# A change to a kernel

A Trainium2 kernel in Tile. Each change is traced through the code before it is run; then its result is given, and at the end why.

## The inputs

From the reference program:

~~~python
D_MODEL = 1024
BATCH = 1
SEQ = 1024
DEPTH = 1
CHUNK = 64
N_MEM = 256
GDN_HEAD_DIM = 128
GDN_WIDTH = D_MODEL
GDN_HEADS = GDN_WIDTH // GDN_HEAD_DIM
CONV_WIDTH = 4
GLA_HEADS = 4
GLA_KEY_WIDTH = D_MODEL // 2
GLA_VAL_WIDTH = D_MODEL
GLA_KEY_DIM = GLA_KEY_WIDTH // GLA_HEADS
GLA_VAL_DIM = GLA_VAL_WIDTH // GLA_HEADS
GLA_GATE_RANK = 16
GLA_GATE_TAU = 16.0
XATTN_HEADS = 4
XATTN_HEAD_DIM = D_MODEL // XATTN_HEADS
D_FF = 4 * D_MODEL
NORM_EPS = 1e-6
IN_SIZES = (GDN_WIDTH, GDN_WIDTH, GDN_WIDTH, GDN_WIDTH, GDN_HEADS, GDN_HEADS,
            GLA_KEY_WIDTH, GLA_KEY_WIDTH, GLA_VAL_WIDTH, GLA_VAL_WIDTH, GLA_GATE_RANK,
            D_MODEL, D_MODEL)
IN_WIDTH = 4 * GDN_WIDTH + 2 * GDN_HEADS + 2 * GLA_KEY_WIDTH + 2 * GLA_VAL_WIDTH + GLA_GATE_RANK + 2 * D_MODEL
kernel_name = "hybrid_gdn_gla_gated_merge_xattn_sqrelu"
_drawn_inputs = setup_inputs
def setup_inputs(seed: int = 0) -> dict:
    key = jax.random.key(seed)
    ks = iter(jax.random.split(key, 32))
    nrm = lambda shape, scale: jax.random.normal(next(ks), shape, jnp.float32) * scale
    gain = lambda n: 1.0 + nrm((DEPTH, n), 0.02)
    a_log = jnp.log(jax.random.uniform(next(ks), (DEPTH, GDN_HEADS), jnp.float32, 1.0, 16.0))
    dt = jnp.exp(jax.random.uniform(next(ks), (DEPTH, GDN_HEADS), jnp.float32, np.log(1e-3), np.log(1e-1)))
    dt_bias = dt + jnp.log(-jnp.expm1(-dt))
    return {
        "x": nrm((BATCH, SEQ, D_MODEL), 1.0),
        "mem": nrm((BATCH, N_MEM, D_MODEL), 1.0),
        "norm_mix_g": gain(D_MODEL),
        "w_in": nrm((DEPTH, D_MODEL, IN_WIDTH), D_MODEL ** -0.5),
        "gdn_conv_w": nrm((DEPTH, CONV_WIDTH, 3 * GDN_WIDTH), CONV_WIDTH ** -0.5),
        "gdn_a_log": a_log,
        "gdn_dt_bias": dt_bias,
        "gdn_norm_g": gain(GDN_HEAD_DIM),
        "gla_w_gate2": nrm((DEPTH, GLA_GATE_RANK, GLA_KEY_WIDTH), GLA_GATE_RANK ** -0.5),
        "gla_b_gate": nrm((DEPTH, GLA_KEY_WIDTH), 0.1),
        "gla_norm_g": gain(GLA_VAL_DIM),
        "w_branch_gdn": nrm((DEPTH, GDN_WIDTH, D_MODEL), GDN_WIDTH ** -0.5),
        "w_branch_gla": nrm((DEPTH, GLA_VAL_WIDTH, D_MODEL), GLA_VAL_WIDTH ** -0.5),
        "w_out": nrm((DEPTH, D_MODEL, D_MODEL), D_MODEL ** -0.5),
        "norm_xattn_g": gain(D_MODEL),
        "norm_mem_g": gain(D_MODEL),
        "xattn_wq": nrm((DEPTH, D_MODEL, D_MODEL), D_MODEL ** -0.5),
        "xattn_wk": nrm((DEPTH, D_MODEL, D_MODEL), D_MODEL ** -0.5),
        "xattn_wv": nrm((DEPTH, D_MODEL, D_MODEL), D_MODEL ** -0.5),
        "xattn_wo": nrm((DEPTH, D_MODEL, D_MODEL), D_MODEL ** -0.5),
        "norm_mlp_g": gain(D_MODEL),
        "mlp_w1": nrm((DEPTH, D_MODEL, D_FF), D_MODEL ** -0.5),
        "mlp_w2": nrm((DEPTH, D_FF, D_MODEL), D_FF ** -0.5),
        "norm_final_g": 1.0 + nrm((D_MODEL,), 0.02),
    }
def setup_inputs(seed=0):
    import zlib
    import numpy as np
    out = dict(_drawn_inputs(seed))
    spreads = {}
    factors = {'norm_mix_g': 3.325,
     'gdn_norm_g': 8.0,
     'gla_b_gate': 3.995,
     'gla_norm_g': 8.0,
     'norm_xattn_g': 8.0,
     'norm_mem_g': 8.0,
     'norm_mlp_g': 14.066,
     'norm_final_g': 8.426}
    for name, (base, spread) in spreads.items():
        noise = np.random.default_rng([zlib.crc32(name.encode()), seed]).standard_normal(out[name].shape)
        drawn = base * np.exp(spread * noise) if base else spread * noise
        out[name] = __import__('jax').numpy.asarray(drawn.astype(out[name].dtype))
    for name, factor in factors.items():
        out[name] = (out[name] * factor).astype(out[name].dtype)
    return out
~~~

## The kernel

This version passes the check below. Parts that the changes do not touch are left out, as marked.

~~~python
from collections import deque
from contextlib import ExitStack
import numpy as np
import concourse.bass as bass
import concourse.tile as tile
from concourse import mybir
from concourse.masks import make_identity
F32 = mybir.dt.float32
F32R = mybir.dt.float32r
AF = mybir.ActivationFunctionType
ALU = mybir.AluOpType
AX = mybir.AxisListType
MUL, ADD, SUB = ALU.mult, ALU.add, ALU.subtract
P = 128
D = 1024
T = 1024
NB = 8
MEM = 256
GH = 8
LH = 4
XH = 4
EPS = 1e-6
HALF = 512
NEG = -1.0e30
URGENT = 4000
NFILL = 5
EARLY = 2
def c3(t):
    return t.rearrange("p (c t) -> p c t", t=P)
def bcol(t, n):
    return t.rearrange("p (c t) -> p c t", t=1).broadcast_to([P, t.shape[1], n])
class Layer:
    def __init__(self, ctx, tc, a):
        self.ctx, self.tc, self.nc, self.a = ctx, tc, tc.nc, a
        self.n = 0
        self.dense = deque()
    def name(self, s):
        self.n += 1
        return f"{s}_{self.n}"
    def pool(self, ctx, name, side, bufs=1):
        return ctx.enter_context(self.tc.tile_pool(name=name, bufs=bufs, side=side, reuse_waits="tile"))
    def til(self, pool, shape, tag, dt=F32, bufs=None):
        kw = {} if bufs is None else {"bufs": bufs}
        return pool.tile(list(shape), dt, tag=tag, name=self.name(tag), **kw)
    def psd(self):
        return self.ps.tile([P, HALF], F32, tag="d", name=self.name("pd"), bufs=4)
    def pss(self):
        return self.ps.tile([P, HALF], F32, tag="s", name=self.name("ps"), bufs=4)
    def urgent(self):
        return self.tc.high_priority(offset=URGENT)
    def push(self, name, gen):
        self.dense.append((name, gen))
    def fill(self, n):
        while n > 0 and self.dense:
            try:
                next(self.dense[0][1])
                n -= 1
            except StopIteration:
                self.dense.popleft()
    def until(self, name):
        while any(k == name for k, _ in self.dense):
            self.fill(1)
    def drain(self):
        while self.dense:
            self.fill(1)
    def mm3(self, out, pairs):
        nc = self.nc
        n = len(pairs)
        for i, ((lh, ll), (rh, rl)) in enumerate(pairs):
            nc.tensor.matmul(out, lh, rh, start=(i == 0), stop=False)
            yield
            nc.tensor.matmul(out, lh, rl, start=False, stop=False)
            yield
            nc.tensor.matmul(out, ll, rh, start=False, stop=(i == n - 1))
            yield
    def all3(self, out, pairs):
        for _ in self.mm3(out, pairs):
            pass
    def pairs_fm(self, w, c0, act, half, m=P, ks=range(NB)):
        hi, lo = act[half]
        return [((w[0][:, k, c0:c0 + m], w[1][:, k, c0:c0 + m]), (hi[:, k, :], lo[:, k, :])) for k in ks]
    def pairs_tm(self, act, tb, w, ks=range(NB)):
        hi, lo = act[tb // 4]
        ts = slice((tb % 4) * P, (tb % 4 + 1) * P)
        return [((hi[:, k, ts], lo[:, k, ts]), (w[0][:, k, :], w[1][:, k, :])) for k in ks]
    def g_fm(self, getw, cols, act, evict, m=P):
        w = getw()
        for j, c0 in enumerate(cols):
            for half in range(2):
                pt = self.psd()
                yield from self.mm3(pt[:m], self.pairs_fm(w, c0, act, half, m))
                with self.urgent():
                    evict(j, half, pt)
    def rsqrt(self, pool, v, n):
        nc = self.nc
        y = self.til(pool, [P, 8], "rs_y", bufs=2)[:, :n]
        t = self.til(pool, [P, 8], "rs_t", bufs=2)[:, :n]
        o = self.til(pool, [P, 8], "rs_o", bufs=3)[:, :n]
        nc.gpsimd.tensor_tensor(y, v, self.mhalf[:, :n], ALU.pow)
        nc.vector.tensor_tensor(t, y, y, MUL)
        nc.vector.tensor_tensor(t, t, v, MUL)
        nc.vector.tensor_scalar(t, t, -0.5, 1.5, MUL, ADD)
        nc.vector.tensor_tensor(o, y, t, MUL)
        return o
    def split(self, raw, hi, lo, lo_eng=None):
        nc = self.nc
        nc.scalar.activation(hi, raw, AF.Copy)
        (lo_eng or nc.gpsimd).tensor_tensor(lo, raw, hi.bitcast(F32), SUB)
    def wunit(self, wp, src, shape, lo_eng=None, bufs=2, raws=3):
        nc = self.nc
        with self.urgent():
            hi = self.til(wp, [P] + shape, "whi", F32R, bufs=bufs)
            lo = self.til(wp, [P] + shape, "wlo", F32R, bufs=bufs)
            st = shape[0] // 2
            for i in range(2):
                s = (slice(None), slice(i * st, (i + 1) * st))
                raw = self.til(wp, [P, st] + shape[1:], "raw", bufs=raws)
                nc.sync.dma_start(raw, src[s])
                self.split(raw, hi[s], lo[s], lo_eng)
        return hi, lo
    def transpose4(self, srcs):
        pt = self.pss()
        for i, s in enumerate(srcs):
            self.nc.tensor.transpose(pt[:, i * P:(i + 1) * P], s, self.ident)
        return pt
    def slot(self, name, shape=(2, NB, HALF), dt=F32R):
        pool = self.bp if name[0] == "A" else self.bp2
        return self.til(pool, (P,) + shape, name, dt, bufs=1)
    def act(self, name):
        t = self.slot(name)
        return t[:, 0], t[:, 1]
    def colsum(self, out, src, n):
        for i in range(n):
            self.nc.tensor.matmul(out[:, i:i + 1], src[:, i * P:(i + 1) * P], self.ones, start=True, stop=True)
    def rms_cols(self, pool, acc, n, scale=1.0 / D):
        pt = self.pss()
        self.colsum(pt, acc, n)
        v = self.til(pool, [P, 16], "n_v", bufs=2)[:, :n]
        self.nc.vector.tensor_scalar(v, pt[:, :n], scale, EPS, MUL, ADD)
        return self.rsqrt(pool, v, n)
    def rows_of(self, r, n):
        pt = self.pss()
        for i in range(n):
            self.nc.tensor.matmul(pt[:, i * P:(i + 1) * P], r[:, i:i + 1].broadcast_to([P, P]), self.ident,
                                  start=True, stop=True)
        return pt
    def sumsq_add(self, pool, acc, blk, src, eng, tag, bufs):
        nc = self.nc
        if blk == 0:
            nc.scalar.activation(acc, src, AF.Square)
            return
        q = self.til(pool, [P, HALF], tag, bufs=bufs)[:, :src.shape[1]]
        nc.scalar.activation(q, src, AF.Square)
        eng.tensor_tensor(acc, acc, q, ADD)
    def scaled_split(self, pool, src, g, rb, hi, lo, lo_eng, tag, bufs):
        q = self.til(pool, [P, HALF], tag, bufs=bufs)
        self.nc.vector.scalar_tensor_tensor(q, src, g, rb, MUL, MUL)
        self.split(q, hi, lo, lo_eng)
    def consts(self):
        nc, a = self.nc, self.a
        cp = self.cp = self.pool(self.ctx, "const", "left")
        self.ident = self.til(cp, [P, P], "ident")
        make_identity(self.tc.nc, self.ident)
        self.mhalf = self.til(cp, [P, 16], "mhalf")
        nc.vector.memset(self.mhalf, -0.5)
        self.ones = self.til(cp, [P, 1], "ones")
        nc.vector.memset(self.ones, 1.0)
        cols = self.til(cp, [P, 56], "cols")
        nc.scalar.dma_start(cols, a["cols"])
        self.g_mix, self.g_x = cols[:, 0:8], cols[:, 8:16]
        self.g_mem, self.g_mlp = cols[:, 16:24], cols[:, 24:32]
        self.b_gate, self.g_fin = cols[:, 32:36], cols[:, 48:56]
        self.a_log, self.dt_bias = cols[:, 39:40], cols[:, 40:41]
        gh = self.til(cp, [P, 3], "ghalf")
        nc.vector.tensor_scalar(gh, cols[:, 36:39], 0.5, None, MUL)
        self.g_gdn, self.g_gla = gh[:, 0:1], gh[:, 1:3]
        self.convw = self.til(cp, [P, 24, 4], "convw")
        nc.scalar.dma_start(self.convw, a["convw"])
        self.tm = self.til(cp, [P, NB, 2, GH], "tm")
        self.geg = self.til(cp, [P, NB, GH], "geg")
        self.gneg = self.til(cp, [P, NB, GH], "gneg")
    def phase0(self, wp):
        nc, a = self.nc, self.a
        with ExitStack() as ctx:
            sp = self.pool(ctx, "p0", "right")
            mraw = self.til(sp, [P, NB, MEM], "mraw", bufs=1)
            mT = self.til(sp, [P, 2, NB, MEM], "mT", F32R, bufs=1)
            with self.urgent():
                for i in range(2):
                    nc.scalar.dma_start(mraw[:, 4 * i:4 * i + 4], a["memT"][:, 4 * i:4 * i + 4])
                for k in range(NB):
                    g = self.g_mem[:, k:k + 1]
                    nc.scalar.activation(mT[:, 0, k], mraw[:, k], AF.Copy, scale=g)
                    nc.vector.scalar_tensor_tensor(mT[:, 1, k], mraw[:, k], g, mT[:, 0, k].bitcast(F32), MUL, SUB)
            xs = []
            for half in range(2):
                x = self.til(sp, [P, NB, HALF], "x", bufs=2)
                for k in range(0, NB, 2):
                    nc.scalar.dma_start(x[:, k:k + 2], a["xT"][:, k:k + 2, half * HALF:(half + 1) * HALF])
                xs.append(x)
            def sums(src, w):
                acc = self.til(sp, [P, HALF], "acc", bufs=3)[:, :w]
                for k in range(NB):
                    self.sumsq_add(sp, acc, k, src[:, k], nc.vector if k % 2 else nc.gpsimd, "sq", 2)
                return acc
            kv, rm = {}, []
            def project(which, u):
                if u == 0:
                    kv[which] = self.til(sp, [P, 2, NB, MEM], "kv", F32R, bufs=1)
                dst = kv[which]
                w = self.wunit(wp, a[which][u], [NB, 256], nc.vector)
                for j in range(2):
                    pt = self.psd()
                    js = slice(j * P, (j + 1) * P)
                    yield from self.mm3(pt[:, :MEM], [((w[0][:, k, js], w[1][:, k, js]),
                                                       (mT[:, 0, k], mT[:, 1, k])) for k in range(NB)])
                    o = u * 2 + j
                    with self.urgent():
                        nc.scalar.activation(dst[:, 0, o, :], pt[:, :MEM], AF.Copy)
                        nc.vector.tensor_tensor(dst[:, 1, o, :], pt[:, :MEM], dst[:, 0, o, :].bitcast(F32), SUB)
            def fold_q(h):
                kT = kv["wk"]
                w = self.wunit(wp, a["wqT"][h], [2, 1024], nc.vector)
                for fb in range(0, NB, 2):
                    pt = self.psd()
                    for j in range(2):
                        fs = slice((fb + j) * P, (fb + j + 1) * P)
                        yield from self.mm3(pt[:, j * MEM:(j + 1) * MEM],
                                            [((w[0][:, k, fs], w[1][:, k, fs]),
                                              (kT[:, 0, 2 * h + k, :], kT[:, 1, 2 * h + k, :])) for k in range(2)])
                    with self.urgent():
                        st = self.til(sp, [P, 2, MEM], "gst", bufs=3)
                        for j in range(2):
                            nc.vector.tensor_tensor(st[:, j, :], pt[:, j * MEM:(j + 1) * MEM], rm[1], MUL)
                        nc.sync.dma_start(self.Gd[h][:, fb:fb + 2, :], st)
            def fold_o(h):
                vT = kv["wv"]
                w = self.wunit(wp, a["wo"][h], [2, 1024])
                for mb in range(2):
                    ms = slice(mb * P, (mb + 1) * P)
                    for half in range(2):
                        pt = self.psd()
                        s = slice(half * HALF, (half + 1) * HALF)
                        yield from self.mm3(pt, [((vT[:, 0, 2 * h + k, ms], vT[:, 1, 2 * h + k, ms]),
                                                  (w[0][:, k, s], w[1][:, k, s])) for k in range(2)])
                        with self.urgent():
                            st = self.til(sp, [P, 2, MEM], "gst", bufs=3)
                            nc.scalar.activation(st.rearrange("p a b -> p (a b)"), pt, AF.Copy, scale=rm[0][:, mb:mb + 1])
                            for j in range(2):
                                nc.sync.dma_start(self.Ud[half * 2 + j][:, 2 * h + mb, :], st[:, j, :])
            def x_norm(half, acc):
                r = self.rms_cols(sp, acc, 4)
                self.fill(16)
                rb = self.rows_of(r, 4)
                hi, lo = self.hT[half]
                for k in range(NB):
                    self.scaled_split(sp, xs[half][:, k], self.g_mix[:, k:k + 1], rb, hi[:, k], lo[:, k],
                                      nc.gpsimd if k % 2 else nc.vector, "sx", 2)
            for u in range(4):
                self.push(f"K{u}", project("wk", u))
            for h in range(XH):
                self.push(f"Q{h}", fold_q(h))
                if h == 1:
                    self.push_gate(wp, sp, 0, 2, "gst", 3, 3)
            for u in range(4):
                self.push(f"V{u}", project("wv", u))
                self.push(f"O{u}", fold_o(u))
                if u == 0:
                    self.push_gate(wp, sp, 2, 2, "gst", 3, 3)
            self.until("K0")
            macc = sums(mraw, MEM)
            self.until("K2")
            rm.append(self.rms_cols(sp, macc, 2))
            self.until("K3")
            pt = self.rows_of(rm[0], 2)
            rm.append(self.til(sp, [P, MEM], "rmb", bufs=1))
            nc.scalar.activation(rm[1], pt[:, :MEM], AF.Copy)
            acc = [sums(xs[i], HALF) for i in range(2)]
            self.until("Q0")
            x_norm(0, acc[0])
            self.until("Q1")
            x_norm(1, acc[1])
            self.drain()
    def log1p(self, e, w):
        nc = self.nc
        nc.scalar.activation(w, e, AF.Copy, bias=1.0)
        nc.vector.scalar_tensor_tensor(e, w, 1.0, e, SUB, SUB)
        nc.scalar.activation(w, w, AF.Ln)
        nc.vector.tensor_tensor(w, w, e, SUB)
    def g_small(self, wp, sp):
        nc = self.nc
        sm = self.sm = self.til(sp, [96, T], "sm", bufs=1)
        def evict(j, half, pt):
            nc.scalar.activation(sm[:, half * HALF:(half + 1) * HALF], pt[:96], AF.Copy)
        return self.g_fm(lambda: self.wunit(wp, self.a["w_small"], [NB, 96]), [0], self.hT, evict, m=96)
    def decay_rows(self, sp):
        nc, sm = self.nc, self.sm
# ... lines 298 to 302 left out
        nc.scalar.activation(e, e, AF.Exp, scale=-1.0)
        self.log1p(e, l)
        nc.vector.scalar_tensor_tensor(l, y, 0.0, l, ALU.max, ADD)
        na = self.til(sp, [P, 1], "na", bufs=1)[:8]
        nc.scalar.activation(na, self.a_log[:8], AF.Exp)
        nc.vector.tensor_scalar(l, l, na, -1.0, MUL, MUL)
        gb = self.til(sp, [P, T], "g1")[:64]
        nc.gpsimd.memset(gb, 0.0)
        nc.vector.tensor_tensor_scan(gb[0:8], self.mask[:8], l, 0.0, MUL, ADD)
        nc.scalar.dma_start(self.gcd, gb[0:8])
        nc.scalar.activation(gb[32:40], sm[32:40], AF.Tanh, scale=0.5)
        nc.vector.tensor_scalar(gb[32:40], gb[32:40], 0.5, 0.5, MUL, ADD)
        return gb
    def decay_cols(self, gb):
        nc = self.nc
        pt = self.pss()
        for c in range(NB):
            nc.tensor.transpose(pt[:, c * 64:(c + 1) * 64], gb[:, c * P:(c + 1) * P], self.ident[:64, :64])
        nc.vector.tensor_copy(self.tm, pt.rearrange("p (a b c) -> p a b c", b=2, c=32)[:, :, :, 0:GH])
        nc.scalar.activation(self.geg, self.tm[:, :, 0], AF.Exp)
        nc.vector.tensor_scalar(self.gneg, self.geg, -1.0, None, MUL)
    def push_gla_qk(self, wp, sp, h):
        nc = self.nc
        qk = [self.til(sp, [P, T], "qk", bufs=3) for _ in range(2)]
        def evict(j, half, pt):
            nc.scalar.activation(qk[j][:, half * HALF:(half + 1) * HALF], pt, AF.Copy,
                                 scale=(float(P) ** -0.5, 1.0)[j])
        self.push(f"qk{h}", self.g_fm(lambda: self.wunit(wp, self.a["w_gla"][3 * h], [NB, 256]),
                                      [0, P], self.hT, evict))
        return qk
    def push_gla_v(self, wp, sp, h):
        nc = self.nc
        v = self.til(sp, [P, NB, 256], "v", bufs=1)
        def gen():
            w = self.wunit(wp, self.a["w_gla"][3 * h + 1], [NB, 256])
            for g in range(4):
                pt = self.psd()
                for j in range(2):
                    yield from self.mm3(pt[:, j * 256:(j + 1) * 256], self.pairs_tm(self.hT, g * 2 + j, w))
                with self.urgent():
                    nc.scalar.activation(v[:, g * 2:g * 2 + 2, :], pt.rearrange("p (a b) -> p a b", a=2), AF.Copy)
        self.push(f"v{h}", gen())
        return v
    def push_gla_r(self, wp, sp, h):
        nc = self.nc
        sr = self.til(sp, [P, 2, T], "sr", bufs=1)
        def evict(j, half, pt):
            s = slice(half * HALF, (half + 1) * HALF)
            th = self.til(sp, [P, HALF], "th", bufs=1)
            nc.scalar.activation(th, pt, AF.Tanh, scale=0.5)
            nc.vector.scalar_tensor_tensor(sr[:, j, s], th, 1.0, pt, ADD, MUL)
        self.push(f"r{h}", self.g_fm(lambda: self.wunit(wp, self.a["w_gla"][3 * h + 2], [NB, 256]),
                                     [0, P], self.hT, evict))
        return sr
# ... lines 357 to 359 left out
        for half in range(2):
# ... lines 361 to 401 left out
    def gla_scores(self, sp, qd, kd, xc, kdec):
        nc = self.nc
        AT = self.til(sp, [P, NB, P], "AT", bufs=1)
# ... lines 405 to 424 left out
    def gla_scan(self, sp, AT, kdt, qdec, v, ge, nfill):
# ... lines 426 to 428 left out
        S = None
        for c in range(NB):
# ... lines 431 to 437 left out
            if c < NB - 1:
# ... lines 439 to 443 left out
                S = S2
            nc.vector.tensor_copy(o[:, c, :], po[:, :256])
            jk = self.til(sp, [P, 256], "jk", bufs=1)
            nc.scalar.activation(jk, o[:, c, :], AF.Square, scale=1.0 / 16.0, accum_out=ss[:, c:c + 1])
            self.fill(nfill)
        vv = self.til(sp, [P, NB], "vv", bufs=2)
        nc.vector.tensor_scalar(vv, ss, 1.0, EPS, MUL, ADD)
# ... lines 451 to 454 left out
        return o
    def gla_out(self, sp, h, o, sr):
        nc = self.nc
        for j in range(2):
            oT = self.til(sp, [P, T], "ex", bufs=4)
            for g in range(2):
                s = slice(g * HALF, (g + 1) * HALF)
                pt = self.transpose4([o[:, g * 4 + i, j * P:(j + 1) * P] for i in range(4)])
                nc.vector.scalar_tensor_tensor(oT[:, s], pt, self.g_gla[:, j:j + 1], sr[:, j, s], MUL, MUL)
            nc.scalar.dma_start(self.obd[2 * h + j], oT)
    def phase_gla(self, wp):
        nc = self.nc
        with ExitStack() as ctx:
            sp = self.pool(ctx, "pgla", "right", bufs=3)
            self.w2g = self.til(sp, [96, 512], "w2g", bufs=1)
            nc.scalar.dma_start(self.w2g, self.a["w2g"])
            self.mask = self.til(sp, [P, T], "mask", bufs=1)
            nc.gpsimd.memset(self.mask, 1.0)
            nc.gpsimd.memset(self.mask[:, 0:T:P], 0.0)
            self.push("small", self.g_small(wp, sp))
            qk = self.push_gla_qk(wp, sp, 0)
            self.until("small")
            self.fill(24)
            bc = self.gla_gate(sp, 0)
            gb = self.decay_rows(sp)
            self.until("qk0")
            for h in range(LH):
                prep = self.gla_prep(sp, qk, bc)
                v = self.push_gla_v(wp, sp, h)
                sr = self.push_gla_r(wp, sp, h)
                self.until(f"v{h}")
                if h == 0:
                    self.decay_cols(gb)
                self.fill(24)
                AT, kdt = self.gla_scores(sp, *prep[:3], qk[1])
                qdec, ge = qk[0], prep[3]
                self.until(f"r{h}")
                if h < LH - 1:
                    qk = self.push_gla_qk(wp, sp, h + 1)
                else:
                    self.push_gate(wp, sp, 2 * EARLY, 1, "th", 1, 3)
                o = self.gla_scan(sp, AT, kdt, qdec, v, ge, 3)
                if h < LH - 1:
                    self.until(f"qk{h + 1}")
                    bc = self.gla_gate(sp, h + 1)
                self.drain()
                self.gla_out(sp, h, o, sr)
    def push_conv(self, wp, sp, sq, name, blk, src, out):
        nc = self.nc
        def gen():
# ... lines 505 to 507 left out
            for half in range(2):
# ... lines 509 to 514 left out
                s = slice(half * HALF, (half + 1) * HALF)
                with self.urgent():
                    nc.scalar.activation(cin[:, 4 + half * HALF:4 + (half + 1) * HALF], pt, AF.Copy)
                    nc.scalar.activation(acc[:, s], pt, AF.Copy, scale=cw[:, 3:4])
# ... lines 519 to 521 left out
            for g in range(2):
                gs = slice(4 * g, 4 * g + 4)
                th = self.til(sq, [P, HALF], "tg", bufs=3)
                nc.scalar.activation(th, acc[:, g * HALF:(g + 1) * HALF], AF.Tanh, scale=0.5)
                nc.vector.scalar_tensor_tensor(o[:, gs], c3(th), 1.0, c3(acc)[:, gs], ADD, MUL)
        self.push(name, gen())
    def gdn_decay(self, sp, sq, h, st):
        nc = self.nc
        dm = st["dm"] = self.til(sp, [P, NB, P], "dm", bufs=2)
        nc.scalar.dma_start(dm.rearrange("p a b -> p (a b)"), self.gcd[h:h + 1, :].broadcast_to([P, T]))
        gl = self.til(sq, [P, NB], "gl", bufs=2)
        nc.vector.tensor_copy(gl, dm[:, :, 127])
        nc.gpsimd.affine_select(dm, dm, pattern=[[0, NB], [1, P]], compare_op=ALU.is_ge, fill=NEG,
                                base=0, channel_multiplier=-1)
        nc.vector.tensor_tensor(dm, dm, self.tm[:, :, 0, h:h + 1].broadcast_to([P, NB, P]), SUB)
        nc.scalar.activation(dm, dm, AF.Exp)
        ge = st["ge"] = self.til(sq, [P, NB], "gge", bufs=2)
        kf = st["kf"] = self.til(sq, [P, NB], "kf", bufs=2)
        nc.vector.tensor_tensor(kf, gl, self.tm[:, :, 0, h], SUB)
        nc.scalar.activation(kf, kf, AF.Exp)
        nc.scalar.activation(ge, gl, AF.Exp)
    def sumsq(self, sp, pt, ss):
        for i in range(4):
            jk = self.til(sp, [P, P], "jk", bufs=1)
            self.nc.scalar.activation(jk, pt[:, i * P:(i + 1) * P], AF.Square, accum_out=ss[:, i:i + 1])
    def gdn_keys(self, sp, sq, h, st):
        nc = self.nc
        k, dm = st["k"], st["dm"]
        kd = st["kd"] = self.til(sp, [P, NB, P], "kdt", bufs=2)
        ss = self.til(sq, [P, NB], "ssk", bufs=2)
# ... lines 552 to 566 left out
        NT = st["NT"] = self.til(sp, [P, NB, P], "NT", bufs=2)
# ... lines 568 to 576 left out
    def gdn_queries(self, sp, sq, st):
        nc = self.nc
        k, q, dm = st["k"], st["q"], st["dm"]
        AT = st["AT"] = self.til(sq, [P, NB, P], "AT", bufs=2)
# ... lines 581 to 593 left out
    def gdn_subst(self, sp, sq, sts):
        nc = self.nc
        C = self.til(sq, [P, 32, 32], "X", bufs=2)
        nc.gpsimd.memset(C[:, :, 16:32], 0.0)
        for e, st in enumerate(sts):
# ... lines 599 to 605 left out
        X = self.til(sq, [P, 32, 32], "X", bufs=2)
# ... lines 607 to 620 left out
        PT, PF = self.subPT, self.til(sp, [P, 16, P], "PF", bufs=1)
# ... lines 622 to 627 left out
    def gdn_inverse(self, sts, PF, nfill):
        nc = self.nc
        PT = self.subPT
# ... lines 631 to 637 left out
        for k in range(3):
            n, s = 96 - 32 * k, slice(32 + 32 * k, P)
            for NT, u, v in groups:
                pt = self.pss()
                for i in range(4):
                    Z = PT[:, v + i, s] if k == 0 else NT[:, u + i, s]
# ... lines 644 to 651 left out
    def gdn_v(self, sp, st):
        nc = self.nc
        v = st["v"] = self.til(sp, [P, NB, P], "v", bufs=2)
        for g in range(2):
            pt = self.transpose4([st["vT"][:, 4 * g + i, :] for i in range(4)])
            gs = slice(4 * g, 4 * g + 4)
            nc.vector.tensor_tensor(v[:, gs, :], c3(pt), bcol(st["vs"][:, gs], P), MUL)
    def gdn_scan(self, sp, hs, sts, nfill):
        nc = self.nc
        hs = list(zip(hs, sts))
        for h, st in hs:
# ... lines 663 to 707 left out
    def push_gdn_z(self, wp, sp, sq, h, st):
        nc = self.nc
        def evict(j, half, pt):
            if half == 0:
                st["sz"] = self.til(sq, [P, 32, 32], "X", bufs=2).rearrange("p a b -> p (a b)")
            s = slice(half * HALF, (half + 1) * HALF)
            th = self.til(sq, [P, HALF], "tg", bufs=3)
            nc.scalar.activation(th, pt, AF.Tanh, scale=0.5)
            nc.vector.scalar_tensor_tensor(st["sz"][:, s], th, 1.0, pt, ADD, MUL)
        self.push(f"z{h}", self.g_fm(lambda: self.wunit(wp, self.a["w_gdn"][4 * h + 3], [NB, P], raws=2),
                                     [0], self.hT, evict))
    def gdn_norm(self, sp, st):
        nc = self.nc
        v = st["v"]
        vv = self.til(sp, [P, NB], "vv", bufs=2)
        nc.vector.scalar_tensor_tensor(vv, st["ss"], 1.0 / P, st["eq"], MUL, ADD)
        f = self.rsqrt(sp, vv, NB)
        nc.vector.tensor_tensor(v, v, bcol(f, P), MUL)
    def gdn_out(self, h, st):
        nc = self.nc
        for g in range(2):
            s = slice(g * HALF, (g + 1) * HALF)
            pt = self.transpose4([st["v"][:, g * 4 + i, :] for i in range(4)])
            nc.vector.scalar_tensor_tensor(st["sz"][:, s], pt, self.g_gdn, st["sz"][:, s], MUL, MUL)
        nc.scalar.dma_start(self.oad[h], st["sz"])
    def push_gate(self, wp, sp, i, n=1, tag="tg", tbufs=3, raws=2):
        nc, a = self.nc, self.a
        src = a["w_gate2"][i // 2] if n == 2 else a["w_gate"][i - 2 * EARLY]
        def evict(j, half, pt):
            t = self.til(sp, [P, HALF], tag, bufs=tbufs)
            nc.scalar.activation(t, pt, AF.Tanh, scale=0.5)
            nc.scalar.dma_start(self.tgd[i + j][:, half * HALF:(half + 1) * HALF], t)
        self.push(f"g{i}", self.g_fm(lambda: self.wunit(wp, src, [NB, n * P], raws=raws), [j * P for j in range(n)],
                                     self.hT, evict))
    def phase_gdn(self, wp):
        nc, a = self.nc, self.a
        with ExitStack() as ctx:
            sp = self.pool(ctx, "pgdn", "right", bufs=2)
            sq = self.pool(ctx, "pgdn2", "right", bufs=2)
            self.subPT = self.til(sp, [P, 16, P], "subPT", bufs=1)
            nc.gpsimd.memset(self.subPT, 0.0)
            for tag in ("v", "X"):
                self.til(sq, [P, T], tag, bufs=2)
            def push_keys(hs):
                sts = [{}, {}]
                for h, st in zip(hs, sts):
                    st["k"] = self.til(sp, [P, NB, P], "k", bufs=4)
                    self.push_conv(wp, sp, sq, f"k{h}", GH + h, a["w_gdn"][4 * h], lambda acc, st=st: st["k"])
                return sts
# ... lines 757 to 761 left out
            for p in range(GH // 2):
# ... lines 763 to 767 left out
                    def out(acc, st=st):
                        st["vT"] = c3(acc)
                        return st["vT"]
# ... lines 771 to 790 left out
                PF = self.gdn_subst(sp, sq, sts)
# ... lines 792 to 801 left out
                if nxt:
                    for st, h in zip(nxt, (2 * p + 2, 2 * p + 3)):
                        self.gdn_decay(sp, sq, h, st)
                self.gdn_scan(sq, hs, sts, NFILL)
                last, sts = list(zip(hs, sts)), nxt
            self.push_gate(wp, sq, next(gates))
            self.fill(12)
            for h, st in last:
                self.gdn_norm(sq, st)
            self.fill(20)
            for h, st in last:
                self.gdn_out(h, st)
            self.drain()
    def load_T(self, pool, src, dst, ks=range(NB)):
        nc = self.nc
        for k in ks:
            for half in range(2):
                raw = self.til(pool, [P, HALF], "q", bufs=4)
                nc.scalar.dma_start(raw, src[k][:, half * HALF:(half + 1) * HALF])
                self.split(raw, dst[half][0][:, k, :], dst[half][1][:, k, :], nc.vector)
    def wslot(self, src, shape):
        nc, wp = self.nc, self.wp
        i = self.wn % 3
        self.wn += 1
        with self.urgent():
            hi = self.til(wp, [P] + shape, f"hi{i}", F32R, bufs=1)
            lo = self.til(wp, [P] + shape, f"lo{i}", F32R, bufs=1)
            st = shape[0] // 2
            for i in range(2):
                s = (slice(None), slice(i * st, (i + 1) * st))
                raw = self.til(wp, [P, st] + shape[1:], "raw", bufs=2)
                nc.sync.dma_start(raw, src[s])
                self.split(raw, hi[s], lo[s])
        return hi, lo
    def phase_merge(self, sp, obT):
        nc, a = self.nc, self.a
        oaT = [self.act("A0"), self.act("A1")]
        def load(src, tag, bufs):
            t = self.til(sp, [P, HALF], tag, bufs=bufs)
            nc.scalar.dma_start(t, src)
            return t
        def hs(half):
            return slice(half * HALF, (half + 1) * HALF)
        def g_yb(u):
            w = self.wslot(a["w_bgla"][u], [NB, 256])
            for j in range(2):
                blk = 2 * u + j
                for half in range(2):
                    tb = load(self.tgd[8 + blk][:, hs(half)], "acc", 2)
                    pt = self.psd()
                    yield from self.mm3(pt, self.pairs_fm(w, j * P, obT, half))
                    with self.urgent():
                        nc.vector.scalar_tensor_tensor(tb, tb, 1.0, pt, ADD, MUL)
                        nc.scalar.dma_start(self.m1d[blk][:, hs(half)], tb)
        mT = []
        def g_ya(u):
            w = self.wslot(a["w_bgdn"][u], [NB, 256])
            if u == 0:
                mT.extend([self.act("B0"), self.act("B1")])
            for j in range(2):
                blk = 2 * u + j
                for half in range(2):
                    ta = load(self.tgd[blk][:, hs(half)], "acc", 2)
                    m1 = load(self.m1d[blk][:, hs(half)], "e", 3)
                    pt = self.psd()
                    yield from self.mm3(pt, self.pairs_fm(w, j * P, oaT, half))
                    with self.urgent():
                        nc.vector.scalar_tensor_tensor(ta, ta, 1.0, pt, ADD, MUL)
                        nc.vector.tensor_tensor(m1, m1, ta, ADD)
                        self.split(m1, mT[half][0][:, blk, :], mT[half][1][:, blk, :],
                                   nc.vector if blk == NB - 1 else None)
        for u in range(4):
            self.push(f"yb{u}", g_yb(u))
# ... lines 875 to 880 left out
        return mT
    def push_halves(self, src, act, evict):
        ws = {}
        def gen(half, u):
            if half == 0 or u == 0:
                ws[u] = self.wslot(src[u], [NB, 256])
            for j in range(2):
                pt = self.psd()
                yield from self.mm3(pt, self.pairs_fm(ws[u], j * P, act, half))
                with self.urgent():
                    evict(2 * u + j, half, pt)
        for u in range(4):
            self.push(f"H0{u}", gen(0, u))
        for u in range(3, -1, -1):
            self.push(f"H1{u}", gen(1, u))
    def phase_out(self, sp, mT):
        nc, a = self.nc, self.a
        x1 = self.xT = self.slot("A0", (NB, T), F32)
        for half in range(2):
            s = slice(half * HALF, (half + 1) * HALF)
            for k in range(0, NB, 2):
                nc.scalar.dma_start(x1[:, k:k + 2, s], a["xT"][:, k:k + 2, s])
        h2 = self.h2 = {}
        self.acc = [self.til(sp, [P, HALF], "acc", bufs=2) for _ in range(2)]
        def evict(blk, half, pt):
            if half not in h2:
                h2[half] = self.act(("A1", "B0")[half])
            xb = x1[:, blk, half * HALF:(half + 1) * HALF]
            hi, lo = h2[half]
            g = self.g_x[:, blk:blk + 1]
            nc.vector.scalar_tensor_tensor(xb, pt, 0.5, xb, MUL, ADD)
            nc.scalar.activation(hi[:, blk], xb, AF.Copy, scale=g)
            nc.vector.scalar_tensor_tensor(lo[:, blk], xb, g, hi[:, blk].bitcast(F32), MUL, SUB)
            self.sumsq_add(sp, self.acc[half], blk if half == 0 else (blk + 2) % NB, xb, nc.gpsimd, "q", 4)
        self.push_halves(a["w_out"], mT, evict)
        self.drain()
    def phase_attn(self, sp):
# ... lines 918 to 921 left out
        def scales(half):
            r = self.rms_cols(sp, self.acc[half], 4)
            rs[half] = self.til(sp, [P, 2, 4], "rsc", bufs=2)
            for i, f in enumerate((sc, -sc)):
                nc.vector.tensor_scalar(rs[half][:, i], r, f, None, MUL)
        def flush():
            h, g, ps = pend.pop()
            if g not in pT:
                pT[g] = self.act(("B1", "A1")[g])
            for mb in range(2):
                pt = self.transpose4([e[:, mb * P:(mb + 1) * P] for e in ps])
                k = 2 * h + mb
                nc.scalar.activation(pT[g][0][:, k, :], pt, AF.Copy)
                nc.vector.tensor_tensor(pT[g][1][:, k, :], pt, pT[g][0][:, k, :].bitcast(F32), SUB)
# ... lines 936 to 965 left out
        self.acc = [self.til(sp, [P, HALF], "acc", bufs=2) for _ in range(2)]
        def evict(blk, half, pt):
            xb = x2[:, blk, half * HALF:(half + 1) * HALF]
            nc.vector.tensor_tensor(xb, pt, xb, ADD)
            self.sumsq_add(sp, self.acc[half], blk if half == 0 else (blk + 2) % NB, xb, nc.gpsimd, "q", 4)
# ... lines 971 to 978 left out
    def norm_mlp(self, sp, half, n):
        nc = self.nc
        r = self.rms_cols(sp, self.acc[half], 4)
        self.fill(n)
        rb = self.rows_of(r, 4)
        hi, lo = self.h3[half] = self.act(("B0", "B1")[half])
        for k in range(NB):
            self.scaled_split(sp, self.xT[:, k, half * HALF:(half + 1) * HALF], self.g_mlp[:, k:k + 1], rb,
                              hi[:, k], lo[:, k], nc.gpsimd if k % 2 else nc.vector, "q", 4)
    def phase_mlp(self, sp):
# ... lines 989 to 1007 left out
        def down(u, s, acc=None):
# ... lines 1009 to 1037 left out
        fin = self.slot("B0", (NB, T), F32)
# ... lines 1039 to 1047 left out
        self.drain()
        self.final(sp, fin, parts[-1], accs[-1])
    def final(self, sp, fin, s, acc):
        nc = self.nc
        n = s.stop - s.start
        r = self.rms_cols(sp, acc, n // P)
        self.fill(8)
        rb = self.rows_of(r, n // P)[:, :n]
        rs = self.til(sp, [P, HALF], "q", bufs=4)[:, :n]
        nc.scalar.activation(rs, rb, AF.Copy)
        dst = self.a["out"].rearrange("(k p) t -> p k t", p=P)
        for k in range(NB):
            g = self.g_fin[:, k:k + 1]
            o, x = fin[:, k, s], self.xT[:, k, s]
            if k % 4 == 3:
                nc.scalar.activation(o, x, AF.Copy, scale=g)
                nc.gpsimd.tensor_tensor(o, o, rs, MUL)
            else:
                nc.vector.scalar_tensor_tensor(o, x, g, rb, MUL, MUL)
            if k % 2:
                (nc.sync if k % 4 == 1 else nc.scalar).dma_start(dst[:, k - 1:k + 1, s], fin[:, k - 1:k + 1, s])
    def run(self):
        tc = self.tc
        self.ps = self.ctx.enter_context(tc.tile_pool(name="ps", bufs=4, space=bass.MemoryType.PSUM))
        dp = self.ctx.enter_context(tc.tile_pool(name="dram", bufs=1, space=bass.MemoryType.DRAM))
        dt = lambda shape, n: dp.tile(list(shape), F32, tag=n, name=n)
        self.Gd = [dt([P, NB, 256], f"Gd{h}") for h in range(XH)]
        self.Ud = [dt([P, NB, 256], f"Ud{h}") for h in range(4)]
        self.gcd = dt([GH, T], "gcd")
        self.obd = [dt([P, T], f"obd{k}") for k in range(NB)]
        self.oad = [dt([P, T], f"oad{k}") for k in range(NB)]
        self.tgd = [dt([P, T], f"tgd{k}") for k in range(16)]
        self.m1d = [dt([P, T], f"m1d{k}") for k in range(NB)]
        self.consts()
        self.bp = self.pool(self.ctx, "big", "left")
        self.hT = [self.act("A0"), self.act("A1")]
        with tc.manual_schedule(engines={mybir.EngineType.PE}):
            with ExitStack() as ctx:
                wp = self.pool(ctx, "w1", "left")
                self.phase0(wp)
                self.phase_gla(wp)
            with ExitStack() as ctx:
                wp = self.pool(ctx, "w2", "left")
                self.phase_gdn(wp)
                sp = self.pool(self.ctx, "plate", "right")
                self.bp2 = self.pool(self.ctx, "big2", "right")
                obT = [self.act("B0"), self.act("B1")]
                self.load_T(sp, self.obd, obT)
                for i in (14, 15):
                    self.push_gate(wp, sp, i, 1, "acc", 2)
                self.drain()
            self.wp, self.wn = self.pool(self.ctx, "w3", "left"), 0
            for i in (2, 1, 0):
                self.til(self.wp, [P, NB, 256], f"hi{i}", F32R, bufs=1)
                self.til(self.wp, [P, NB, 256], f"lo{i}", F32R, bufs=1)
            mT = self.phase_merge(sp, obT)
            self.phase_out(sp, mT)
            self.phase_attn(sp)
            self.phase_mlp(sp)
def _units(w, cols, n):
    w = w[:, cols]
    width = w.shape[1] // n
    return np.ascontiguousarray(w.reshape(8, P, n, width).transpose(2, 1, 0, 3))
def _rows(w, n):
    r, c = w.shape
    return np.ascontiguousarray(w.reshape(n, r // n // P, P, c).transpose(0, 2, 1, 3))
def _layout(i):
# ... lines 1115 to 1118 left out
    gq, gk, gv, gz, ga, gb, lq, lk, lv, lr, lg, ta, tb = [np.arange(off[j], off[j + 1]) for j in range(13)]
    A = {}
# ... lines 1121 to 1137 left out
    w2g = np.zeros((96, 512), w.dtype)
# ... lines 1139 to 1141 left out
    cols = np.zeros((P, 56), w.dtype)
# ... lines 1143 to 1164 left out
def kernel(**inputs):
# ... lines 1166 to 1169 left out
    for name, v in _layout(inputs).items():
        arrays[f"in_{name}_dram"] = v
        a[name] = nc.dram_tensor(f"in_{name}_dram", v.shape, mybir.dt.from_np(v.dtype), kind="ExternalInput").ap()
    a["out"] = nc.dram_tensor("out_0_dram", (D, T), F32, kind="ExternalOutput").ap()
# ... lines 1174 to 1179 left out
~~~

## The check

Each version is built for the chip and then run in the instruction-level simulator with its race detector on. The run must end, and the outputs must be finite and agree with the reference within bounds. A version can fail by a data race, a semaphore race, a deadlock, NaN or inf, wrong values, a read of memory that it has not written, or a refusal by the build. The simulator fills memory that was never written with NaN and refuses most reads of bytes that still belong to an earlier tile. Tile gives a tile its slot at its first write; tiles of one tag take their slots in the order in which the code first writes them, while other ready work may be reordered; a deadlock over slots is found when the kernel is built.

## Change 1, to the kernel above

~~~diff
--- before.py
+++ after.py
@@ -83,14 +83,15 @@
         hi, lo = act[tb // 4]
         ts = slice((tb % 4) * P, (tb % 4 + 1) * P)
         return [((hi[:, k, ts], lo[:, k, ts]), (w[0][:, k, :], w[1][:, k, :])) for k in ks]
-    def g_fm(self, getw, cols, act, evict, m=P):
+    def g_fm(self, getw, cols, act, evict, m=P, halves_first=False):
         w = getw()
-        for j, c0 in enumerate(cols):
-            for half in range(2):
-                pt = self.psd()
-                yield from self.mm3(pt[:m], self.pairs_fm(w, c0, act, half, m))
-                with self.urgent():
-                    evict(j, half, pt)
+        n = len(cols)
+        for i in range(2 * n):
+            j, half = (i % n, i // n) if halves_first else (i // 2, i % 2)
+            pt = self.psd()
+            yield from self.mm3(pt[:m], self.pairs_fm(w, cols[j], act, half, m))
+            with self.urgent():
+                evict(j, half, pt)
     def rsqrt(self, pool, v, n):
         nc = self.nc
         y = self.til(pool, [P, 8], "rs_y", bufs=2)[:, :n]
@@ -166,7 +167,8 @@
         self.ones = self.til(cp, [P, 1], "ones")
         nc.vector.memset(self.ones, 1.0)
         cols = self.til(cp, [P, 56], "cols")
-        nc.scalar.dma_start(cols, a["cols"])
+        with self.urgent():
+            nc.sync.dma_start(cols, a["cols"])
         self.g_mix, self.g_x = cols[:, 0:8], cols[:, 8:16]
         self.g_mem, self.g_mlp = cols[:, 16:24], cols[:, 24:32]
         self.b_gate, self.g_fin = cols[:, 32:36], cols[:, 48:56]
@@ -175,7 +177,7 @@
         nc.vector.tensor_scalar(gh, cols[:, 36:39], 0.5, None, MUL)
         self.g_gdn, self.g_gla = gh[:, 0:1], gh[:, 1:3]
         self.convw = self.til(cp, [P, 24, 4], "convw")
-        nc.scalar.dma_start(self.convw, a["convw"])
+        nc.sync.dma_start(self.convw, a["convw"])
         self.tm = self.til(cp, [P, NB, 2, GH], "tm")
         self.geg = self.til(cp, [P, NB, GH], "geg")
         self.gneg = self.til(cp, [P, NB, GH], "gneg")
@@ -187,7 +189,7 @@
             mT = self.til(sp, [P, 2, NB, MEM], "mT", F32R, bufs=1)
             with self.urgent():
                 for i in range(2):
-                    nc.scalar.dma_start(mraw[:, 4 * i:4 * i + 4], a["memT"][:, 4 * i:4 * i + 4])
+                    nc.sync.dma_start(mraw[:, 4 * i:4 * i + 4], a["memT"][:, 4 * i:4 * i + 4])
                 for k in range(NB):
                     g = self.g_mem[:, k:k + 1]
                     nc.scalar.activation(mT[:, 0, k], mraw[:, k], AF.Copy, scale=g)
@@ -196,7 +198,7 @@
             for half in range(2):
                 x = self.til(sp, [P, NB, HALF], "x", bufs=2)
                 for k in range(0, NB, 2):
-                    nc.scalar.dma_start(x[:, k:k + 2], a["xT"][:, k:k + 2, half * HALF:(half + 1) * HALF])
+                    nc.sync.dma_start(x[:, k:k + 2], a["xT"][:, k:k + 2, half * HALF:(half + 1) * HALF])
                 xs.append(x)
             def sums(src, w):
                 acc = self.til(sp, [P, HALF], "acc", bufs=3)[:, :w]
@@ -258,28 +260,29 @@
                                       nc.gpsimd if k % 2 else nc.vector, "sx", 2)
             for u in range(4):
                 self.push(f"K{u}", project("wk", u))
+                if u == 1:
+                    self.push_gate(wp, sp, 0, 2, "gst", 3, 3)
             for h in range(XH):
                 self.push(f"Q{h}", fold_q(h))
-                if h == 1:
-                    self.push_gate(wp, sp, 0, 2, "gst", 3, 3)
             for u in range(4):
                 self.push(f"V{u}", project("wv", u))
                 self.push(f"O{u}", fold_o(u))
-                if u == 0:
+                if u == 1:
                     self.push_gate(wp, sp, 2, 2, "gst", 3, 3)
+            acc = [sums(xs[i], HALF) for i in range(2)]
+            macc = sums(mraw, MEM)
             self.until("K0")
-            macc = sums(mraw, MEM)
+            self.fill(16)
+            x_norm(0, acc[0])
+            self.until("K1")
+            self.fill(8)
+            x_norm(1, acc[1])
+            self.until("g0")
+            rm.append(self.rms_cols(sp, macc, 2))
             self.until("K2")
-            rm.append(self.rms_cols(sp, macc, 2))
-            self.until("K3")
             pt = self.rows_of(rm[0], 2)
             rm.append(self.til(sp, [P, MEM], "rmb", bufs=1))
             nc.scalar.activation(rm[1], pt[:, :MEM], AF.Copy)
-            acc = [sums(xs[i], HALF) for i in range(2)]
-            self.until("Q0")
-            x_norm(0, acc[0])
-            self.until("Q1")
-            x_norm(1, acc[1])
             self.drain()
     def log1p(self, e, w):
         nc = self.nc
@@ -309,7 +312,7 @@
         gb = self.til(sp, [P, T], "g1")[:64]
         nc.gpsimd.memset(gb, 0.0)
         nc.vector.tensor_tensor_scan(gb[0:8], self.mask[:8], l, 0.0, MUL, ADD)
-        nc.scalar.dma_start(self.gcd, gb[0:8])
+        nc.sync.dma_start(self.gcd, gb[0:8])
         nc.scalar.activation(gb[32:40], sm[32:40], AF.Tanh, scale=0.5)
         nc.vector.tensor_scalar(gb[32:40], gb[32:40], 0.5, 0.5, MUL, ADD)
         return gb
@@ -461,13 +464,13 @@
                 s = slice(g * HALF, (g + 1) * HALF)
                 pt = self.transpose4([o[:, g * 4 + i, j * P:(j + 1) * P] for i in range(4)])
                 nc.vector.scalar_tensor_tensor(oT[:, s], pt, self.g_gla[:, j:j + 1], sr[:, j, s], MUL, MUL)
-            nc.scalar.dma_start(self.obd[2 * h + j], oT)
+            nc.sync.dma_start(self.obd[2 * h + j], oT)
     def phase_gla(self, wp):
         nc = self.nc
         with ExitStack() as ctx:
             sp = self.pool(ctx, "pgla", "right", bufs=3)
             self.w2g = self.til(sp, [96, 512], "w2g", bufs=1)
-            nc.scalar.dma_start(self.w2g, self.a["w2g"])
+            nc.sync.dma_start(self.w2g, self.a["w2g"])
             self.mask = self.til(sp, [P, T], "mask", bufs=1)
             nc.gpsimd.memset(self.mask, 1.0)
             nc.gpsimd.memset(self.mask[:, 0:T:P], 0.0)
@@ -528,7 +531,7 @@
     def gdn_decay(self, sp, sq, h, st):
         nc = self.nc
         dm = st["dm"] = self.til(sp, [P, NB, P], "dm", bufs=2)
-        nc.scalar.dma_start(dm.rearrange("p a b -> p (a b)"), self.gcd[h:h + 1, :].broadcast_to([P, T]))
+        nc.sync.dma_start(dm.rearrange("p a b -> p (a b)"), self.gcd[h:h + 1, :].broadcast_to([P, T]))
         gl = self.til(sq, [P, NB], "gl", bufs=2)
         nc.vector.tensor_copy(gl, dm[:, :, 127])
         nc.gpsimd.affine_select(dm, dm, pattern=[[0, NB], [1, P]], compare_op=ALU.is_ge, fill=NEG,
@@ -729,16 +732,16 @@
             s = slice(g * HALF, (g + 1) * HALF)
             pt = self.transpose4([st["v"][:, g * 4 + i, :] for i in range(4)])
             nc.vector.scalar_tensor_tensor(st["sz"][:, s], pt, self.g_gdn, st["sz"][:, s], MUL, MUL)
-        nc.scalar.dma_start(self.oad[h], st["sz"])
+        nc.sync.dma_start(self.oad[h], st["sz"])
     def push_gate(self, wp, sp, i, n=1, tag="tg", tbufs=3, raws=2):
         nc, a = self.nc, self.a
         src = a["w_gate2"][i // 2] if n == 2 else a["w_gate"][i - 2 * EARLY]
         def evict(j, half, pt):
             t = self.til(sp, [P, HALF], tag, bufs=tbufs)
             nc.scalar.activation(t, pt, AF.Tanh, scale=0.5)
-            nc.scalar.dma_start(self.tgd[i + j][:, half * HALF:(half + 1) * HALF], t)
+            nc.sync.dma_start(self.tgd[i + j][:, half * HALF:(half + 1) * HALF], t)
         self.push(f"g{i}", self.g_fm(lambda: self.wunit(wp, src, [NB, n * P], raws=raws), [j * P for j in range(n)],
-                                     self.hT, evict))
+                                     self.hT, evict, halves_first=n == 2))
     def phase_gdn(self, wp):
         nc, a = self.nc, self.a
         with ExitStack() as ctx:
@@ -817,7 +820,7 @@
         for k in ks:
             for half in range(2):
                 raw = self.til(pool, [P, HALF], "q", bufs=4)
-                nc.scalar.dma_start(raw, src[k][:, half * HALF:(half + 1) * HALF])
+                nc.sync.dma_start(raw, src[k][:, half * HALF:(half + 1) * HALF])
                 self.split(raw, dst[half][0][:, k, :], dst[half][1][:, k, :], nc.vector)
     def wslot(self, src, shape):
         nc, wp = self.nc, self.wp
@@ -838,7 +841,7 @@
         oaT = [self.act("A0"), self.act("A1")]
         def load(src, tag, bufs):
             t = self.til(sp, [P, HALF], tag, bufs=bufs)
-            nc.scalar.dma_start(t, src)
+            nc.sync.dma_start(t, src)
             return t
         def hs(half):
             return slice(half * HALF, (half + 1) * HALF)
@@ -852,7 +855,7 @@
                     yield from self.mm3(pt, self.pairs_fm(w, j * P, obT, half))
                     with self.urgent():
                         nc.vector.scalar_tensor_tensor(tb, tb, 1.0, pt, ADD, MUL)
-                        nc.scalar.dma_start(self.m1d[blk][:, hs(half)], tb)
+                        nc.sync.dma_start(self.m1d[blk][:, hs(half)], tb)
         mT = []
         def g_ya(u):
             w = self.wslot(a["w_bgdn"][u], [NB, 256])
@@ -899,7 +902,7 @@
         for half in range(2):
             s = slice(half * HALF, (half + 1) * HALF)
             for k in range(0, NB, 2):
-                nc.scalar.dma_start(x1[:, k:k + 2, s], a["xT"][:, k:k + 2, s])
+                nc.sync.dma_start(x1[:, k:k + 2, s], a["xT"][:, k:k + 2, s])
         h2 = self.h2 = {}
         self.acc = [self.til(sp, [P, HALF], "acc", bufs=2) for _ in range(2)]
         def evict(blk, half, pt):
@@ -1065,7 +1068,7 @@
             else:
                 nc.vector.scalar_tensor_tensor(o, x, g, rb, MUL, MUL)
             if k % 2:
-                (nc.sync if k % 4 == 1 else nc.scalar).dma_start(dst[:, k - 1:k + 1, s], fin[:, k - 1:k + 1, s])
+                nc.sync.dma_start(dst[:, k - 1:k + 1, s], fin[:, k - 1:k + 1, s])
     def run(self):
         tc = self.tc
         self.ps = self.ctx.enter_context(tc.tile_pool(name="ps", bufs=4, space=bass.MemoryType.PSUM))
~~~

### Trace

1. The diff, hunk by hunk.
- `g_fm`: one loop over `i`, with an optional order that runs all columns of half 0 before half 1 (tag "d" banks, `pt[:m]`).
- `consts`: the `cols` and `convw` loads move to `nc.sync`, and `cols` becomes urgent.
- `phase0`: the `memT` and `xT` loads move to `nc.sync`.
- `phase0` order: g0 is pushed after K1 and g2 after O1. The sums come first, `x_norm(0)` falls inside K1, `x_norm(1)` inside g0, then `rms_cols(macc)`, then `rows_of` after K2 (tags acc, sq, n_v, rs_*, sx, gst, s).
- `decay_rows`, `gla_out`, `phase_gla`, `gdn_decay`, `gdn_out`, `load_T`, `phase_merge`, `phase_out`, `final`: DMAs move from scalar to sync.
- `push_gate`: its store moves to sync, and it passes `halves_first=n == 2`.

2. `g_fm` indices. With `halves_first` false and two columns, i=0..3 gives (j, half) = (0,0), (0,1), (1,0), (1,1), the old sequence. With one column, i=0,1 gives (0,0), (0,1), which serves `g_small` (m=96), z and the single gates. With `halves_first` true and n=2, i=0..3 gives (0,0), (1,0), (0,1), (1,1). Every pair occurs once, and `evict(j, half, pt)` stores to `tgd[i + j]` at that half. The local `n` in `g_fm` is separate from the `n` of `push_gate`. Each pair takes 8 × 3 = 24 yields and one "d" bank, so groups do not share a bank. This closes by the index table.

3. Does g0 read `hT` before it is written? The queue is K0, K1, g0, K2, K3, Q0.. . `project` takes 2 × 24 = 48 yields. `until("K0")` makes 48 steps. On the next `fill(1)`, StopIteration pops K0 and `n` is still 1, so K1 takes step 1. `self.fill(16)` brings K1 to 17, and the `self.fill(16)` in `x_norm(0)` brings it to 33. Only then are `rows_of` and the writes of `hT[0]` emitted. K1 has 15 steps left, so g0 has not started.

4. `until("K1")` finishes K1 and, in the same `fill(1)` that pops it, takes g0's step 1, a matmul on `hT[0]`, k=0, which is already written. `self.fill(8)` brings g0 to 9, and the 16 inside `x_norm(1)` to 25. Steps 1–24 are (0,0) and step 25 opens (1,0), both on half 0. Half 1 begins at step 49. `hT[1]` is emitted after step 25, so the first read of it, in `until("g0")`, follows its writes. The old order would have reached half 1 at step 25, before `hT[1]` was written; `halves_first` is what closes this.

5. Who fills `rm` before it is read? `until("g0")` ends with K2 step 1. `rm.append(self.rms_cols(sp, macc, 2))` makes `rm[0]`. `until("K2")` ends at K3 step 1; then `rows_of(rm[0], 2)` and the `rmb` copy make `rm[1]`. Q0 follows K3, so it runs only in `self.drain()`, and its `rm[1]` is present. `fold_o` reads `rm[0]` later still. Both are closed.

6. Rotation of slots. `rs_o` has bufs=3, and phase0 allocates r of half 0, r of half 1, then `rm[0]`: three tiles, so none evicts `rm[0]` before the last O. `acc` has bufs=3: acc[0], acc[1], macc. `n_v`, `rs_y` and `rs_t` have bufs=2 for three uses, but each is consumed inside its call or by the following vector work, so the third use waits only for work emitted earlier. `sq` holds 7 tiles per sum in the order acc0, acc1, macc; each is released by its add. No tag size or buf count changes, so SBUF use does not grow.

7. Can the new order form a cycle over weight slots? `whi`/`wlo` have 2 slots: K0 takes 0, K1 takes 1, g0 waits for K0's matmuls, K2 for K1's, K3 for g0's. The units open in the same order in which PE consumes them. `raw` has 3 slots: K0 uses raws 1,2; K1 3,4; g0 5,6; K2 7,8; K3 9,10. Raw 10 waits for the split of raw 7, which waits for K1's matmuls. On PE those stand partly after the colsum of acc[0], which needs the x loads, so a possible cycle is x loads queued on SP behind raw 10.

8. Resolving that: raw 10 gets its slot only when the release of raw 7 has been placed. That release depends on the K2 split, then on K1's matmuls, then on the colsum, then on the x loads, so the x loads stand earlier in any order that the scheduler can build. Urgency can put only earlier raws ahead, and those up to raw 6 wait at most on K0's matmuls, which need `mT` and no x. The `memT` loads on the same queue have no producer. The suspicion closes.

9. Other PE stops. `colsum(acc[0])` needs `x`, ACT squares and adds; none of these waits on K1. `rows_of` in `x_norm(0)` needs r, from GpSimd and VectorE. The "s" banks (4) take colsum, rows, colsum, rows, colsum, rows; the fifth needs the first, already read by its `tensor_scalar`. The "d" banks are evicted under `urgent` into `kv` or `gst`. `kv` (bufs=1) is retaken by V0, after every Q, as queued. g2 after O1 reads completed `hT`.

10. `gst`, bufs=3, now serves g0's four tiles first, then Q's. Each is [P, 512] fp32 or [P, 2, 256], 2048 bytes a partition either way, and is freed by its sync store. For their data the stores wait only for evictions of finished matmul groups. Each order is fixed by the code, so this closes.

11. DMAs moved to sync. Are DRAM round trips through `gcd`, `obd`, `oad`, `tgd`, `m1d` now ordered only by one queue? The Trainium skill, in its DMA page, says that two DMAs on one queue are not ordered and the reader must wait for the writer's completion semaphore. These buffers are `dp.tile` tiles, so read-after-write dependencies are tracked and a wait is generated by Tile, whichever engine issues. The pairs were on a single queue (scalar) before as well, and the tracking does not rest on the queue. The same page counts SP and ACT both as HWDGE for plain copies; none of these DMAs casts, accumulates or transposes. The `gcd` broadcast repeats only its source, which that page allows.

12. `cols` under `urgent`: its first readers (`gh`, the `g_mem` scale) depend on the load. The store of `fin` in `final` covers blocks k-1 and k after both are written. Both close.

13. Partly hidden bodies (`decay_rows`, `gdn_scan`, `gdn_subst`, `phase_attn`, `phase_mlp` and others) are not guessed at; the printed changes there are DMA engine swaps, and no visible caller changes the arguments of `g_fm` other than `push_gate`.

14. Weighing: no fault survives. The riskiest new access is g0's read of `hT[1]` after `x_norm(1)` is placed inside g0. It is closed by `halves_first=n == 2` with 25 steps taken against the 48 of half 0. The remaining doubt is the crowded SP queue with urgent loads, for which no cycle was found. The forecast is a pass.

Verdict before the run: it passes the check (chance of passing: 90 in 100).

### Result

The version passed the check.

## Why change 1 passed

A near version read memory that it had not written, or went out of bounds:

~~~text
RuntimeError: Attempt to read data for sbuf tensor A1_11_134 (id: 16) accessed memory that's uninitialized
~~~

From that version to this one:

~~~diff
--- before.py
+++ after.py
@@ -276,5 +276,5 @@
             x_norm(0, acc[0])
             self.until("K1")
-            self.fill(40)
+            self.fill(8)
             x_norm(1, acc[1])
             self.until("g0")
~~~

The most exposed read is unit g0's read of `hT[1]`, because g0 is now pushed after K1 and `x_norm(1)` is emitted while g0 runs. `until("K1")` pops K1 and takes g0's step 1. `self.fill(8)` brings g0 to 9, and `self.fill(16)` inside `x_norm` brings it to 25, before `rows_of` and the writes of `hi, lo = self.hT[half]`. Each pair of column and half takes 8 × 3 = 24 steps. With `halves_first=n == 2`, steps 1 to 48 read only `hT[0]`, so step 25 is safe with 23 steps to spare.

The near version has `self.fill(40)` instead. Its count is 1 + 40 + 16 = 57, so steps 49 to 57 issue nine matmuls on `hT[1]` before anything has written it. The message names `A1_11_134`. `name()` numbers tiles in the order of the `til` calls: `consts` makes nine, then `self.act("A0")` is 10 and `self.act("A1")` is 11, so `A1_11` is `hT[1]`. The message names no instruction, but these nine matmuls are the reads of `hT[1]` that stand before its writes.

The deciding rule is in the code and the message: a generator step emits its matmul at once in program order, and the simulator refuses a matmul's read of unwritten SBUF. The column-first order with `self.fill(8)` would touch `hT[1]` at step 25, still before its writes; that version was not run.

The trace in hindsight. The forecast was right. Step 4 decided it: g0 stands at 1, 9, then 25, against 48 steps on half 0, and the near version's 57 confirms that count. Step 11 rests partly on left-out lines, since the reader of `oad` is not printed, and step 8 argues from scheduler order; the pass settles, for the simulator, that neither the crowded sync queue nor the DRAM round trips failed. It settles nothing about the chip.

To carry over. When a hand-stepped generator is interleaved with the code that writes its operands, add up every step taken before those writes, including fills inside helpers and the step taken when the previous unit is popped, and compare it with the step that first reads them.
